# A change to a kernel

A Trainium2 kernel in Tile. Each change is traced through the code before it is run; then its result is given, and at the end why.

## The inputs

From the reference program:

~~~python
D_MODEL = 1024
BATCH = 1
SEQ = 256
DEPTH = 2
CHUNK = 128
EPS = 1e-6
A_GROUPS = 4
A_GROUP_DIM = 128
A_WIDTH = A_GROUPS * A_GROUP_DIM
B_HEADS = 4
B_KEY_DIM = 64
B_VAL_DIM = 128
B_QK_WIDTH = B_HEADS * B_KEY_DIM
B_V_WIDTH = B_HEADS * B_VAL_DIM
B_GATE_RANK = 16
B_GATE_NORMALIZER = 16.0
EVEN_SPLITS = (A_WIDTH, A_WIDTH, B_QK_WIDTH, B_QK_WIDTH, B_GATE_RANK, B_V_WIDTH, B_V_WIDTH)
EVEN_IN = sum(EVEN_SPLITS)
EVEN_MIX_WIDTH = A_WIDTH + B_V_WIDTH
C_HEADS = 16
C_HEAD_DIM = 64
C_WIDTH = C_HEADS * C_HEAD_DIM
ODD_SPLITS = (C_WIDTH, C_WIDTH, C_WIDTH, C_WIDTH, C_HEADS)
ODD_IN = sum(ODD_SPLITS)
D_FF_DENSE = 2816
N_EXPERTS = 8
TOP_K = 2
D_FF_EXPERT = 3584
N_EVEN = (DEPTH + 1) // 2
N_ODD = DEPTH // 2
kernel_name = "hybrid_gmlp_gla_fox_moe_trunk"
_drawn_inputs = setup_inputs
def setup_inputs(seed: int = 0) -> dict:
    key = jax.random.key(seed)
    ks = iter(jax.random.split(key, 32))
    f32 = jnp.float32
    def nrm(shape, scale):
        return jax.random.normal(next(ks), shape, f32) * scale
    def gain(shape):
        return 1.0 + 0.05 * jax.random.normal(next(ks), shape, f32)
    d = D_MODEL
    return {
        "x": jax.random.normal(next(ks), (BATCH, SEQ, d), f32),
        "even_norm_mix": gain((N_EVEN, d)),
        "even_w_in": nrm((N_EVEN, d, EVEN_IN), d ** -0.5),
        "even_gate_up": nrm((N_EVEN, B_GATE_RANK, B_QK_WIDTH), B_GATE_RANK ** -0.5),
        "even_gate_bias": nrm((N_EVEN, B_QK_WIDTH), 0.1),
        "even_w_s": nrm((N_EVEN, A_GROUPS, CHUNK, CHUNK), CHUNK ** -0.5),
        "even_b_s": 1.0 + 0.1 * jax.random.normal(next(ks), (N_EVEN, A_GROUPS, CHUNK), f32),
        "even_ln_g": gain((N_EVEN, A_WIDTH)),
        "even_ln_b": nrm((N_EVEN, A_WIDTH), 0.02),
        "even_head_g": gain((N_EVEN, B_HEADS, B_VAL_DIM)),
        "even_w_o": nrm((N_EVEN, EVEN_MIX_WIDTH, d), EVEN_MIX_WIDTH ** -0.5),
        "even_norm_ffn": gain((N_EVEN, d)),
        "even_ffn_w1": nrm((N_EVEN, d, D_FF_DENSE), d ** -0.5),
        "even_ffn_w3": nrm((N_EVEN, d, D_FF_DENSE), d ** -0.5),
        "even_ffn_w2": nrm((N_EVEN, D_FF_DENSE, d), D_FF_DENSE ** -0.5),
        "odd_norm_mix": gain((N_ODD, d)),
        "odd_w_in": nrm((N_ODD, d, ODD_IN), d ** -0.5),
        "odd_forget_bias": 2.0 + 0.5 * jax.random.normal(next(ks), (N_ODD, C_HEADS), f32),
        "odd_q_g": gain((N_ODD, C_HEAD_DIM)),
        "odd_k_g": gain((N_ODD, C_HEAD_DIM)),
        "odd_w_o": nrm((N_ODD, C_WIDTH, d), C_WIDTH ** -0.5),
        "odd_norm_ffn": gain((N_ODD, d)),
        "odd_router": nrm((N_ODD, d, N_EXPERTS), d ** -0.5),
        "odd_exp_w1": nrm((N_ODD, N_EXPERTS, d, D_FF_EXPERT), d ** -0.5),
        "odd_exp_w3": nrm((N_ODD, N_EXPERTS, d, D_FF_EXPERT), d ** -0.5),
        "odd_exp_w2": nrm((N_ODD, N_EXPERTS, D_FF_EXPERT, d), D_FF_EXPERT ** -0.5),
        "final_norm": gain((d,)),
    }
def setup_inputs(seed=0):
    import zlib
    import numpy as np
    out = dict(_drawn_inputs(seed))
    spreads = {}
    factors = {'even_ln_b': 3.491, 'odd_q_g': 4.599, 'odd_k_g': 4.676}
    for name, (base, spread) in spreads.items():
        noise = np.random.default_rng([zlib.crc32(name.encode()), seed]).standard_normal(out[name].shape)
        drawn = base * np.exp(spread * noise) if base else spread * noise
        out[name] = __import__('jax').numpy.asarray(drawn.astype(out[name].dtype))
    for name, factor in factors.items():
        out[name] = (out[name] * factor).astype(out[name].dtype)
    return out
~~~

## The kernel

This version passes the check below. Parts that the changes do not touch are left out, as marked.

~~~python
import numpy as np
from contextlib import ExitStack
import concourse.bass as bass
import concourse.tile as tile
from concourse import mybir
from concourse.bass import ds
F32 = mybir.dt.float32
F32R = mybir.dt.float32r
BF16 = mybir.dt.bfloat16
U32 = mybir.dt.uint32
I32 = mybir.dt.int32
AF = mybir.ActivationFunctionType
OP = mybir.AluOpType
AX = mybir.AxisListType
D = 1024
EPS = 1e-6
RAW_A, RAW_B, SPB = 5, 9, 4
SP_EVEN, SP_FFN = 1, 1
ND = 4
AT = (7, 12)
NT = ((), (0, 2))
RAW_ORDER = (7, 0, 2, 1, 3, 6, 4, 5, 8)
LEVELS = (64, 32, 16, 8, 4, 2, 1)
C_TRI, C_STRICT, C_ONES, C_IOTA, C_EI, C_N = 0, 128, 256, 384, 512, 520
E_U, E_LM, E_N = 0, 1152, 1152 + 448
def shape_constants():
# ... lines 27 to 34 left out
    for i, m in enumerate(LEVELS):
        b = (t // (2 * m)) * 2 * m + m - 1
        u[i if i < 4 else i + 1] = np.where(t > b, (p > b) & (p <= t), (p > t) & (p <= b))
        s = p
        r = np.arange(64)[None, :]
        tt = (r // m) * 2 * m + m + r % m
# ... lines 41 to 47 left out
def body(tc, A, out):
    nc = tc.nc
    V, S, T, G = nc.vector, nc.scalar, nc.tensor, nc.gpsimd
    ctx = ExitStack()
    with ctx:
        perm = ctx.enter_context(tc.tile_pool(name="perm", bufs=1))
        rawp = ctx.enter_context(tc.tile_pool(name="rawp", bufs=RAW_A))
        sp = ctx.enter_context(tc.tile_pool(name="sp", bufs=SPB))
        sm = ctx.enter_context(tc.tile_pool(name="sm", bufs=2))
        psum = ctx.enter_context(tc.tile_pool(name="psum", bufs=1, space=bass.MemoryType.PSUM))
        def P_mm():
            return psum.tile([128, 512], F32, name="mm", tag="mm", bufs=4)
        def P_tr():
            return psum.tile([128, 512], F32, name="tr", tag="tr", bufs=2)
        def P_y():
            return psum.tile([128, 512], F32, name="y", tag="y", bufs=2)
        big = ctx.enter_context(tc.tile_pool(name="big", bufs=1))
        x = perm.tile([128, 2, D], F32, name="x")
        xsrc = A["x"].rearrange("o (a p) d -> p (o a) d", p=128)
        ident = perm.tile([128, 128], F32, name="ident")
# ... lines 68 to 70 left out
        nhalf = perm.tile([128, 16], F32, name="nhalf")
        G.memset(nhalf, -0.5)
        cst = perm.tile([128, C_N], F32, name="cst")
        rr = perm.tile([128, 8, 8], F32, name="rr")
        small = perm.tile([128, 3], F32, name="small")
# ... lines 76 to 79 left out
        def bcast(ap, n):
            return bass.AP(tensor=ap.tensor, offset=ap.offset, ap=[[0, 128], [1, n]])
        def gain(ap, eng=None):
            g = sm.tile([128, D], F32, name="gain", tag="gain", bufs=1)
            (eng or nc.gpsimd).dma_start(g, bcast(ap, D))
            return g
        gains = []
        class Slot:
            def __init__(self, pool, tag):
                self.pool, self.tag = pool, tag
            def tile(self, shape, dtype, name, tag):
                return self.pool.tile(shape, dtype, name=name, tag=self.tag)
        raws = [rawp] * RAW_A
        count, once = [0], {}
        def raw_tile(k, n):
            src = once.pop(count[0], None)
            if src is None:
                src = raws[count[0] % len(raws)]
                count[0] += 1
            r = src.tile([128, 2048], F32, name="raw", tag="raw")
            return r[:, :k * n].rearrange("p (k n) -> p k n", k=k)
        def load(ap, fine=False):
            k, n = ap.shape[1], ap.shape[2]
            step = min(k, 2048 // n)
            res = []
            for k0 in range(0, k, step):
                r = raw_tile(step, n)
                m = 1 if fine else step
                for j in range(0, step, m):
                    nc.sync.dma_start(r[:, j:j + m], ap[:, k0 + j:k0 + j + m])
                res.append(r)
            return res
        def whole():
            return tuple(sp.tile([128, 1024], F32R, name=n, tag=n) for n in ("wh", "wl"))
        def extra(pool, tag):
            def pair():
                t = pool.tile([128, 2, 1024], F32R, name="w", tag=tag)
                return t[:, 0], t[:, 1]
            return pair
        pairs, turn_of = [], [0]
        def phase(*more):
            pairs[:] = [whole] * SPB + list(more)
            turn_of[0] = 0
        def pair():
            turn_of[0] += 1
            return pairs[(turn_of[0] - 1) % len(pairs)]()
# ... lines 126 to 139 left out
        def mm3(ps, a, w, start, stop):
            T.matmul(ps, a[0], w[0], start=start, stop=False)
            T.matmul(ps, a[0], w[1], start=False, stop=False)
            mm_last[:] = [T.matmul(ps, a[1], w[0], start=False, stop=stop).ins]
        mm_last = []
        def wcols(ap, c0, n):
            return ap[:, c0:c0 + n].rearrange("(k p) n -> p k n", p=128)
        def rstd_of(ss, n, scale):
            m = sm.tile([128, 16], F32, name="m", tag="ms")
            V.tensor_scalar(m[:, :n], ss, scale, EPS, op0=OP.mult, op1=OP.add)
            r = sm.tile([128, 16], F32, name="r", tag="rstd")
            G.tensor_tensor(r[:, :n], m[:, :n], nhalf[:, :n], op=OP.pow)
            return r
        def rstd_log(ss, n, scale):
            m = sm.tile([128, 16], F32, name="m", tag="ms")[:, :n]
            V.tensor_scalar(m, ss, scale, EPS, op0=OP.mult, op1=OP.add)
            r = sm.tile([128, 16], F32, name="r", tag="rstd")
# ... lines 157 to 159 left out
            t = sm.tile([128, 16], F32, name="t", tag="rt")[:, :n]
# ... lines 161 to 164 left out
            return r
        def to_T(src, n, dst_h, dst_l, d0):
            pt = P_tr()
            for j in range(n):
                T.transpose(pt[:, j * 128:(j + 1) * 128], src[:, j * 128:(j + 1) * 128], ident)
            pv = pt[:, :n * 128].rearrange("p (j t) -> p j t", j=n)
            hv, lv = dst_h[:, d0:d0 + n], dst_l[:, d0:d0 + n]
            a = S.activation(hv, pv, AF.Copy)
            return a, V.tensor_sub(lv, pv, hv.bitcast(F32))
        def rms(tt, g, after=None, h=None):
            if h is None:
                h = sm.tile([128, D], F32, name="h", tag="h")
            ss = sm.tile([128, 1], F32, name="ss", tag="ss")
            S.activation(h, x[:, tt], AF.Square, accum_out=ss)
            if after is None:
                r = rstd_of(ss, 1, 1.0 / D)
            else:
                with tc.issue_after(after.ins):
                    r = rstd_of(ss, 1, 1.0 / D)
            for c in range(2):
                cs = slice(c * 512, (c + 1) * 512)
                yield c, h, V.scalar_tensor_tensor(h[:, cs], x[:, tt, cs], r[:, 0:1], g[:, cs],
                                                   op0=OP.mult, op1=OP.mult)
        def norm_T(g):
            hh = perm.tile([128, 8, 256], F32R, name="hTh", tag="hTh")
            hl = perm.tile([128, 8, 256], F32R, name="hTl", tag="hTl")
            after = None
            for tt in range(2):
                ts = slice(tt * 128, (tt + 1) * 128)
                for half, h, after in rms(tt, g, after):
                    if not mm_last:
                        to_T(h[:, half * 512:(half + 1) * 512], 4, hh[:, :, ts], hl[:, :, ts], half * 4)
                yield hh, hl
                if mm_last:
                    with tc.issue_after(mm_last[-1]):
                        for half in range(2):
                            to_T(h[:, half * 512:(half + 1) * 512], 4, hh[:, :, ts], hl[:, :, ts], half * 4)
                yield hh, hl
        def tsl(a, k, tt):
            return (a[0][:, k, tt * 128:(tt + 1) * 128], a[1][:, k, tt * 128:(tt + 1) * 128])
        later = []
        def flush():
            while later:
                later.pop(0)()
        def proj_g(aT, src, sink, n=512, tt_outer=False):
            w = split(load(src))
            K = len(w)
            ps = [P_mm(), P_mm()]
            if tt_outer:
                order = [(k, tt) for tt in range(2) for k in range(K)]
            else:
                order = [(k, tt) for k in range(K) for tt in range(2)]
            for i, (k, tt) in enumerate(order):
                mm3(ps[tt][:, :n], tsl(aT, k, tt), w[k], k == 0, k == K - 1)
                if k == K - 1:
                    sink(tt, ps[tt][:, :n])
                if i == 5:
                    flush()
                yield
        def proj_T_g(aT, rs, sink, nb=4):
            w = split(rs)
            ps = [P_mm() for _ in range(nb)]
            for k in range(8):
                for j in range(nb):
                    wh, wl = (w[k][i][:, j * 128:(j + 1) * 128] for i in range(2))
                    o = ps[j][:, :256]
                    T.matmul(o, wh, aT[0][:, k], start=k == 0, stop=False)
                    T.matmul(o, wh, aT[1][:, k], start=False, stop=False)
                    T.matmul(o, wl, aT[0][:, k], start=False, stop=k == 7)
                    if k == 7:
                        sink(j, o)
                    if j % 2 == 1:
                        yield
        def drain(g):
            for _ in g:
                pass
        def weave(mains, side):
            wait = 0
            for m in mains:
                for _ in m:
                    while side is not None and wait <= 0:
                        wait = next(side, None)
                        if wait is None:
                            side = None
                    wait = (wait or 0) - 1
            if side is not None:
                drain(side)
        def proj(*a, **k):
            drain(proj_g(*a, **k))
        def proj_T(*a, **k):
            drain(proj_T_g(*a, **k))
        def logsig(pool, dst, z, n, bias=0.0):
            p = z.shape[0]
            a = pool.tile([p, n], F32, name="lsa") if hasattr(pool, "tile") else pool[:, 0]
            S.activation(a, z, AF.Abs, bias=bias)
            S.activation(a, a, AF.Exp, scale=-1.0)
            S.activation(a, a, AF.Ln, bias=1.0)
            if isinstance(bias, float):
                V.scalar_tensor_tensor(dst, z, 0.0, a, op0=OP.min, op1=OP.subtract)
            else:
                b = pool[:, 1]
                V.tensor_scalar(b, z, bias, 0.0, op0=OP.add, op1=OP.min)
                V.tensor_sub(dst, b, a)
        def add_x(tt, c0, n, ps):
            V.tensor_add(x[:, tt, c0:c0 + n], x[:, tt, c0:c0 + n], ps)
        def out_proj(mixT, src, norm):
            for c in range(2):
                g = proj_g(mixT, wcols(src, c * 512, 512),
                           lambda tt, ps, c=c: add_x(tt, c * 512, 512, ps), tt_outer=True)
                for i, _ in enumerate(g):
                    if c == 1 and i in AT:
                        next(norm)
            return next(norm, None)
        last_silu = None
        def gated(ps1, ps3, n, pool=None):
            nonlocal last_silu
            s1 = (pool or sm).tile([128, 512], F32, name="s1", tag="s1", bufs=2)[:, :n]
            last_silu = S.activation(s1, ps1, AF.Silu)
            V.tensor_mul(s1, ps3, s1)
            return s1
        def dense_ffn(aT, fp, norm0, norm):
            w1, w3, w2 = (A[f"even_ffn_w{i}"][0] for i in (1, 3, 2))
            F = w1.shape[1]
            fs = [(0, F % 512)] * (F % 512 > 0) + [(f0, 512) for f0 in range(F % 512, F, 512)]
            def turn(s1, n):
                res = []
                for tt in range(2):
                    fh = fp.tile([128, 4, 128], F32R, name="fh", tag="fh", bufs=2)
                    fl = fp.tile([128, 4, 128], F32R, name="fl", tag="fl", bufs=2)
                    to_T(s1[tt], n // 128, fh, fl, 0)
                    res.append((fh, fl))
                return res
            def down(f0, n, fT, norm=None):
                w = split(load(w2[f0:f0 + n].rearrange("(k p) n -> p k n", p=128)))
                K = n // 128
                for tt in range(2):
                    y = [P_y(), P_y()]
                    for k in range(K):
                        for c in range(2):
                            mm3(y[c], (fT[tt][0][:, k], fT[tt][1][:, k]),
                                tuple(q[:, c * 512:(c + 1) * 512] for q in w[k]), k == 0, k == K - 1)
                        if norm is not None and k in NT[tt]:
                            hT = next(norm)
                    for c in range(2):
                        add_x(tt, c * 512, 512, y[c])
                if norm is not None:
                    return next(norm)
            prev = None
            for i, (f0, n) in enumerate(fs):
                p1, p3 = {}, {}
                g1 = proj_g(aT, wcols(w1, f0, n), p1.__setitem__, n, tt_outer=i == 0)
                g3 = proj_g(aT, wcols(w3, f0, n), p3.__setitem__, n, tt_outer=i == 0)
                for _ in range(9 if i else 8):
                    next(g1)
                if i == 0:
                    for _ in range(8):
                        next(g3)
                    next(norm0)
                if prev is not None:
                    fT = turn(prev[0], prev[2])
                drain(g1)
                if prev is not None:
                    down(prev[1], prev[2], fT)
                drain(g3)
                prev = ([gated(p1[tt], p3[tt], n, fp) for tt in range(2)], f0, n)
            return down(prev[1], prev[2], turn(prev[0], prev[2]), norm)
        def even_mixer(mx):
            win = A["even_w_in"][0]
            nc.sync.dma_start(x[:, 0], xsrc[:, 0])
            g = gain(A["even_norm_mix"], nc.sync)
            nc.sync.dma_start(x[:, 1], xsrc[:, 1])
            rg = load(wcols(win, 1536, 128))
            rq = load(wcols(win, 1024, 512))
            gu = mx.tile([17, 256], F32, name="gu")
            nc.sync.dma_start(gu[0:16], A["even_gate_up"][0])
            nc.sync.dma_start(gu[16:17], A["even_gate_bias"])
            cse = mx.tile([128, E_N], F32, name="cse", tag="cse")
            nc.sync.dma_start(cse, A["cse"])
            lng = mx.tile([128, 512], F32, name="lng")
            nc.sync.dma_start(lng, bcast(A["even_ln_g"], 512))
            lnb = mx.tile([128, 512], F32, name="lnb")
            nc.sync.dma_start(lnb, bcast(A["even_ln_b"], 512))
            ws = mx.tile([128, 4, 128], F32, name="ws")
            bs = mx.tile([128, 4, 128], F32, name="bs")
            hg = mx.tile([128, 512], F32, name="hg")
            *_, hT = norm_T(g)
            gains.append(gain(A["even_norm_ffn"]))
            qT = mx.tile([128, 2, 256], F32, name="qT")
            kT = mx.tile([128, 2, 256], F32, name="kT")
            def sink_qk(j, ps):
                if j < 2:
                    S.activation(qT[:, j], ps, AF.Copy, scale=0.125)
                else:
                    S.activation(kT[:, j - 2], ps, AF.Copy)
            glT = mx.tile([32, 256], F32, name="glT")
# ... lines 360 to 364 left out
            lah = mx.tile([128, 2, 256], F32R, name="lah")
            lal = mx.tile([128, 2, 256], F32R, name="lal")
# ... lines 367 to 370 left out
            la = mx.tile([128, 512], F32, name="la")
# ... lines 372 to 374 left out
            um = mx.tile([128, 9, 128], F32R, name="um", tag="um")
            S.activation(um, cse[:, E_U:E_U + 1152].rearrange("p (u t) -> p u t", u=9), AF.Copy)
            lmask = mx.tile([128, 7, 64], I32, name="lmask")
# ... lines 378 to 385 left out
            vb = mx.tile([128, 2, 512], F32, name="vb")
            aT = mx.tile([128, 2, 2, 2, 128], F32, name="aT")
            st = mx.tile([128, 2, 256], F32, name="state")
            sog = mx.tile([128, 2, 512], F32, name="sog")
            vn = mx.tile([128, 2, 512], F32, name="vn")
            po, ro = {}, {}
            def linear_attention():
                E0 = big.tile([128, 4, 2, 2, 128], F32, name="E0", tag="b0")
                E1 = big.tile([128, 3, 2, 2, 128], F32, name="E1", tag="b1")
                KD = mx.tile([128, 2, 128], F32, name="KD")
                CU = mx.tile([128, 2, 128], F32, name="CU")
# ... lines 397 to 432 left out
                kd = mx.tile([128, 256], F32, name="kd")
                V.tensor_copy(kd, pt[:, :256])
                yield 1
                for i, m in enumerate(LEVELS):
                    W = mx.tile([128, 2, 2, 128], F32, name="W", tag="W", bufs=2)
                    def lv(ap):
                        return ap.rearrange("p a (n w m) -> p (a n) w m", w=2, m=m)
# ... lines 440 to 473 left out
                for c in range(2):
# ... lines 475 to 484 left out
                    sq = sm.tile([128, 512], F32, name="sqo", tag="h")
                    S.activation(sq, po[c], AF.Square)
                    ss = sm.tile([128, 4], F32, name="sso", tag="sso")
# ... lines 488 to 490 left out
            def sink_v(tt, ps):
                gv = sm.tile([128, 512], F32, name="gv", tag="s1", bufs=2)
                S.activation(gv, ps, AF.Gelu_apprx_tanh)
                sta = sm.tile([128, 6], F32, name="sta", tag="st")
                V.bn_stats(sta, gv)
                mv = sm.tile([128, 2], F32, name="mv", tag="mv")
                V.bn_aggr(mv, sta)
                r = rstd_of(mv[:, 1:2], 1, 1.0)
                V.tensor_scalar(gv, gv, mv[:, 0:1], r[:, 0:1], op0=OP.subtract, op1=OP.mult)
                V.tensor_mul(gv, gv, lng)
                V.tensor_add(vn[:, tt], gv, lnb)
            def sink_vb(tt, ps):
                S.activation(vb[:, tt], ps, AF.Copy)
                ro[tt, "vb"] = True
            uT = mx.tile([128, 4, 256], F32, name="uT", tag="cse")
            mix = {}
            def spatial():
                mix["h"] = big.tile([128, 8, 256], F32R, name="mTh", tag="b0")
                mix["l"] = big.tile([128, 8, 256], F32R, name="mTl", tag="b1")
                for c in range(2):
# ... lines 511 to 514 left out
                    a = sm.tile([128, 4, 128], F32, name="a", tag="s1", bufs=2)
# ... lines 516 to 521 left out
            def sink_og(tt, ps):
                S.activation(sog[:, tt], ps, AF.Silu)
                V.tensor_mul(sog[:, tt], sog[:, tt], hg)
            def mains():
                yield proj_g(hT, wcols(win, 512, 512), sink_v)
                G.affine_select(ws, ws, pattern=[[0, 4], [1, 128]], base=0, channel_multiplier=-1,
                                compare_op=OP.is_ge, fill=0.0)
                yield proj_g(hT, wcols(win, 1552, 512), sink_vb)
                yield proj_T_g(hT, load(wcols(win, 0, 512)),
                               lambda j, ps: S.activation(uT[:, j], ps, AF.Gelu_apprx_tanh))
                og = proj_g(hT, wcols(win, 2064, 512), sink_og, tt_outer=True)
                for i in range(2):
                    next(og)
                spatial()
                yield og
            weave(mains(), linear_attention())
            for c in range(2):
                ob = sm.tile([128, 512], F32, name="ob", tag="s1", bufs=2)
                for h in range(4):
                    V.scalar_tensor_tensor(ob[:, h * 128:(h + 1) * 128], po[c][:, h * 128:(h + 1) * 128],
                                           ro[c][:, h:h + 1], sog[:, c, h * 128:(h + 1) * 128],
                                           op0=OP.mult, op1=OP.mult)
                to_T(ob, 4, mix["h"][:, :, c * 128:(c + 1) * 128], mix["l"][:, :, c * 128:(c + 1) * 128], 4)
            return lambda norm: out_proj((mix["h"], mix["l"]), A["even_w_o"][0], norm)
        def odd_mixer(hT, norm, mx, slots, dram):
            win = A["odd_w_in"][0]
            fr = raw_tile(8, 128)
            V.memset(fr, 0.0)
            nc.gpsimd.dma_start(fr[:, :, 0:16], wcols(win, 4096, 16))
            gk = mx.tile([128, 1], F32, name="gk")
            V.tensor_scalar(gk, small[:, 0:1], small[:, 1:2], 0.125, op0=OP.mult, op1=OP.mult)
            gains.append(gain(A["odd_norm_ffn"]))
            qT = big.tile([128, 8, 256], F32, name="fqT", tag="b0")
            kT = big.tile([128, 8, 256], F32, name="fkT", tag="b1")
            def sink_qk(dst, scale, c):
                def f(tt, ps):
                    sq = sm.tile([128, 512], F32, name="sqh", tag="h")
                    S.activation(sq, ps, AF.Square)
                    ss = sm.tile([128, 8], F32, name="ssh", tag="sso")
                    V.tensor_reduce(ss, sq.rearrange("p (h d) -> p h d", h=8), axis=AX.X, op=OP.add)
                    r = rstd_log(ss, 8, 1.0 / 64)
                    n = sm.tile([128, 512], F32, name="qn", tag="s1", bufs=2)
                    V.tensor_mul(n.rearrange("p (h d) -> p h d", h=8),
                                 ps.rearrange("p (h d) -> p h d", h=8),
                                 r[:, 0:8, None].to_broadcast([128, 8, 64]))
                    def turn():
                        pt = P_tr()
                        for j in range(4):
                            T.transpose(pt[:, j * 128:(j + 1) * 128], n[:, j * 128:(j + 1) * 128], ident)
                        pv = pt.rearrange("p (j t) -> p j t", j=4)
                        dv = dst[:, c * 4:(c + 1) * 4, tt * 128:(tt + 1) * 128]
                        if scale is None:
                            S.activation(dv, pv, AF.Copy)
                        else:
                            V.tensor_scalar(dv, pv, scale, None, op0=OP.mult)
                    later.append(turn)
                return f
            g = proj_g(hT, wcols(win, 0, 512), sink_qk(qT, None, 0), tt_outer=True)
            for _ in range(8):
                next(g)
            next(norm)
            drain(g)
            tmp = slots[7].tile([128, 2048], F32, name="tmp", tag="raw")
            lsp = tmp[0:16, 0:1024].rearrange("p (a t) -> p a t", a=4)
            lfT, cT = lsp[:, 0], lsp[:, 1]
            lf, cn = (tmp[:, 1024 + 32 * i:1056 + 32 * i].rearrange("p (a h) -> p a h", a=2) for i in range(2))
            proj_T(hT, [fr], lambda j, ps: logsig(lsp[:, 2:4], lfT, ps[0:16], 256, small[0:16, 2:3]), nb=1)
            pt = P_tr()
            for tt in range(2):
# ... lines 591 to 593 left out
            pc = P_y()
            T.matmul(pc[:, 0:16], tri, lf[:, 0], start=True, stop=True)
            T.matmul(pc[:, 16:32], ones, lf[:, 0], start=True, stop=False)
            T.matmul(pc[:, 16:32], tri, lf[:, 1], start=False, stop=True)
            pd = P_y()
            T.matmul(pd[0:16, 0:128], lf[:, 0], tri, start=True, stop=True)
            T.matmul(pd[0:16, 128:256], lf[:, 0], ones, start=True, stop=False)
            T.matmul(pd[0:16, 128:256], lf[:, 1], tri, start=False, stop=True)
            V.tensor_copy(cn.rearrange("p a h -> p (a h)"), pc[:, 0:32])
            V.tensor_copy(cT, pd[0:16, 0:256])
            cd = dram.tile([16, 256], F32, name="cd")
            nc.gpsimd.dma_start(cd, cT)
            CB1 = [slots[i].tile([128, 8, 256], F32, name="CB1", tag="raw") for i in range(2)]
            CB0 = slots[2].tile([128, 2, 8, 128], F32, name="CB0", tag="raw")
# ... lines 608 to 616 left out
            v = slots[3].tile([128, 2, D], F32, name="v", tag="raw")
            def sink_vv(c):
                return lambda tt, ps: S.activation(v[:, tt, c * 512:(c + 1) * 512], ps, AF.Copy)
            proj(hT, wcols(win, 2048, 512), sink_vv(0))
            rs = mx.tile([128, 2, 16], F32, name="rs", tag="sel")
            oall = slots[4].tile([128, 2, D], F32, name="oall", tag="raw")
            lp = slots[6].tile([128, 4, 512], F32, name="lp", tag="raw")
            turns = [0, 0]
            def scores(tt, hs):
# ... lines 626 to 634 left out
                mx_ = sm.tile([128, 4], F32, name="mx", tag="mx")
# ... lines 636 to 639 left out
                nm = sm.tile([128, 4], F32, name="nm", tag="nm")
# ... lines 641 to 645 left out
            def turn_p(lg):
                pt = P_tr()
                for j in range(4):
                    T.transpose(pt[:, j * 128:(j + 1) * 128], lg[:, j * 128:(j + 1) * 128], ident)
                pT = lp[:, 2 + turns[1] % 2]
                turns[1] += 1
                V.tensor_copy(pT, pt)
                return pT
            def values(tt, hs, pT, po):
                for j, h in enumerate(hs):
                    for sb in range(tt + 1):
                        T.matmul(po[:, (h % 8) * 64:(h % 8 + 1) * 64],
                                 pT[:, (j * (tt + 1) + sb) * 128:(j * (tt + 1) + sb + 1) * 128],
                                 v[:, sb, h * 64:(h + 1) * 64], start=sb == 0, stop=sb == tt)
            pos_ = {}
            def attention(tt, hb, h0):
# ... lines 662 to 678 left out
                if h0 + 2 * nh == hb * 8 + 8:
                    ri = sm.tile([128, 8], F32, name="ri", tag="ri")
# ... lines 681 to 687 left out
            og = slots[5].tile([128, 2, D], F32, name="og", tag="raw")
            def sink_og(c):
                return lambda tt, ps: V.tensor_copy(og[:, tt, c * 512:(c + 1) * 512], ps)
            def finish(tt):
                S.activation(og[:, tt], og[:, tt], AF.Sigmoid)
                for c in range(2):
                    o = og[:, tt, c * 512:(c + 1) * 512]
                    V.tensor_mul(o, oall[:, tt, c * 512:(c + 1) * 512], o)
                    to_T(o, 4, mh[:, :, tt * 128:(tt + 1) * 128], ml[:, :, tt * 128:(tt + 1) * 128], 4 * c)
            weave([proj_g(hT, wcols(win, 3072, 512), sink_og(0))], attention(0, 1, 8))
            last = proj_g(hT, wcols(win, 3584, 512), sink_og(1), tt_outer=True)
            def head():
                for _ in range(8):
                    next(last)
                    yield
            weave([head()], attention(1, 1, 8))
            weave([last], attention(1, 1, 12))
            mh = big.tile([128, 8, 256], F32R, name="fmh", tag="b0")
            ml = big.tile([128, 8, 256], F32R, name="fml", tag="b1")
            for tt in range(2):
                finish(tt)
            return lambda: out_proj((mh, ml), A["odd_w_o"][0], iter([None] * 3))
        def moe(mp):
            ew1, ew3, ew2 = (A[f"odd_exp_w{i}"][0] for i in (1, 3, 2))
            FC = ew1.shape[2] // 512
            def w_of(e, f):
                return (wcols(ew1[e], f * 512, 512), wcols(ew3[e], f * 512, 512),
                        ew2[e, f * 512:(f + 1) * 512].rearrange("(k p) n -> p k n", p=128))
            cb = cst[:, C_TRI:C_TRI + 128].bitcast(BF16)
            V.tensor_copy(cb, cst[:, C_STRICT:C_STRICT + 256])
            rw = sm.tile([128, 8, 16], F32R, name="rw", tag="s1", bufs=2)
            S.activation(rw[:, :, 0:8], rr, AF.Copy)
            V.tensor_sub(rw[:, :, 8:16], rr, rw[:, :, 0:8].bitcast(F32))
            hn = [sm.tile([128, D], F32, name="hn", tag="h") for _ in range(2)]
            iota_e = cst[:, C_EI:C_EI + 8]
            lg = mp.tile([128, 2, 8], F32, name="lgt")
            v8 = mp.tile([128, 2, 8], F32, name="v8")
            i8 = mp.tile([128, 2, 8], U32, name="i8")
            f8 = mp.tile([128, 2, 2], F32, name="f8")
            oh = mp.tile([128, 2, 8], F32, name="oh")
            mask = mp.tile([128, 2, 8], F32, name="mask")
            maskb = mp.tile([128, 2, 8], BF16, name="maskb")
            pos = mp.tile([128, 2, 8], F32, name="pos")
# ... lines 731 to 735 left out
            def q(op, /, *a, **k):
                with ExitStack() as st:
                    for i in queue.values():
                        st.enter_context(tc.issue_after(i))
                    r = op(*a, **k)
                queue[r.ins.engine] = r.ins
                return r
            hT = (perm.tile([128, 8, 256], F32R, name="hTh", tag="hTh"),
                  perm.tile([128, 8, 256], F32R, name="hTl", tag="hTl"))
            ss = mp.tile([128, 2, 2], F32, name="ss2")
            rs = mp.tile([128, 2], F32, name="rs2")
            pt, pl = {}, {}
            w1 = []
            def half(c):
                return slice(c * 512, (c + 1) * 512)
            def square(tt, c):
                q(S.activation, hn[tt][:, half(c)], x[:, tt, half(c)], AF.Square,
                  accum_out=ss[:, tt, c:c + 1])
            def rstd(tt):
                q(V.tensor_tensor, rs[:, tt:tt + 1], ss[:, tt, 0:1], ss[:, tt, 1:2], op=OP.add)
                q(V.tensor_scalar, rs[:, tt:tt + 1], rs[:, tt:tt + 1], 1.0 / D, EPS,
                  op0=OP.mult, op1=OP.add)
                q(G.tensor_tensor, rs[:, tt:tt + 1], rs[:, tt:tt + 1], nhalf[:, 0:1], op=OP.pow)
            def scale(tt, c):
                q(V.scalar_tensor_tensor, hn[tt][:, half(c)], x[:, tt, half(c)], rs[:, tt:tt + 1],
                  gains[2][:, half(c)], op0=OP.mult, op1=OP.mult)
            def turn_h(tt, c):
                pt[tt, c] = P_tr()
                for j in range(4):
                    q(T.transpose, pt[tt, c][:, j * 128:(j + 1) * 128],
                      hn[tt][:, (c * 4 + j) * 128:(c * 4 + j + 1) * 128], ident)
            def hi_h(tt, c):
                q(S.activation, hT[0][:, c * 4:c * 4 + 4, tt * 128:(tt + 1) * 128],
                  pt[tt, c].rearrange("p (j t) -> p j t", j=4), AF.Copy)
            def lo_h(tt, c):
                ts = slice(tt * 128, (tt + 1) * 128)
                q(V.tensor_sub, hT[1][:, c * 4:c * 4 + 4, ts],
                  pt[tt, c].rearrange("p (j t) -> p j t", j=4),
                  hT[0][:, c * 4:c * 4 + 4, ts].bitcast(F32))
            def hi_w(i):
                wh = sp.tile([128, 1024], F32R, name="wh", tag="wh").rearrange("p (k n) -> p k n", k=2)
                wl = sp.tile([128, 1024], F32R, name="wl", tag="wl").rearrange("p (k n) -> p k n", k=2)
                q(S.activation, wh, l1[i // 2][:, (i % 2) * 2:(i % 2) * 2 + 2], AF.Copy)
                w1.append((wh, wl))
            def lo_w(i):
                for j in range(2):
                    q(V.tensor_sub, w1[i][1][:, j], l1[i // 2][:, (i % 2) * 2 + j], w1[i][0][:, j].bitcast(F32))
            def route(tt, c):
                if c == 0:
                    pl[tt] = P_mm()[:, 0:16]
                for k in range(4 * c, 4 * c + 4):
                    a = tsl(hT, k, tt)
                    q(T.matmul, pl[tt], a[0], rw[:, k], start=k == 0, stop=False)
                    q(T.matmul, pl[tt], a[1], rw[:, k], start=False, stop=k == 7)
            def top(tt):
                yield q(V.tensor_reduce, lg[:, tt], pl[tt].rearrange("p (a e) -> p e a", a=2),
                        axis=AX.X, op=OP.add)
                yield q(V.max, v8[:, tt], lg[:, tt])
                yield q(V.max_index, i8[:, tt], v8[:, tt], lg[:, tt])
                yield q(V.tensor_copy, f8[:, tt], i8[:, tt, 0:2])
                yield q(V.tensor_scalar, oh[:, tt], iota_e, f8[:, tt, 0:1], None, op0=OP.is_equal)
                yield q(V.scalar_tensor_tensor, maskb[:, tt], iota_e, f8[:, tt, 1:2], oh[:, tt],
                        op0=OP.is_equal, op1=OP.add)
            def place(tt):
                if tt:
                    q(T.matmul, pp[1][:, 0:8], cb[:, 128:256], maskb[:, 0], start=True, stop=False)
                q(T.matmul, pp[tt][:, 0:8], cb[:, 0:128], maskb[:, tt], start=tt == 0, stop=True)
            def select(tt):
                yield q(V.scalar_tensor_tensor, mask[:, tt], iota_e, f8[:, tt, 1:2], oh[:, tt],
                        op0=OP.is_equal, op1=OP.add)
                yield q(V.scalar_tensor_tensor, pos[:, tt], pp[tt][:, 0:8], 1.0, mask[:, tt],
                        op0=OP.add, op1=OP.mult)
                yield q(V.tensor_scalar, sel0[:, tt], iota, pos[:, tt, 0:1], None, op0=OP.is_equal)
            def collect(c):
                pt["x", c] = P_tr()
                for j in range(4):
                    k = c * 4 + j
                    for tt in range(2):
                        q(T.matmul, pt["x", c][:, j * 128:(j + 1) * 128],
                          hn[tt][:, k * 128:(k + 1) * 128], sel0[:, tt].bitcast(F32),
                          start=tt == 0, stop=tt == 1)
            def dense(tt, i):
                if i == 0:
                    pl["d", tt] = P_mm()
                for k in range(ND):
                    a, w = tsl(hT, k, tt), [v[:, k % 2] for v in w1[k // 2]]
                    q(T.matmul, pl["d", tt], a[i == 1], w[i == 2], start=i + k == 0,
                      stop=i == 2 and k == ND - 1)
            def hi_d(tt):
                q(S.activation, fs[:, tt], pl["d", tt], AF.Copy)
            def hi_x(c):
                q(S.activation, xb[0][:, c * 4:c * 4 + 4, 0:128],
                  pt["x", c].rearrange("p (j t) -> p j t", j=4), AF.Copy)
            def lo_x(c):
                q(V.tensor_sub, xb[1][:, c * 4:c * 4 + 4, 0:128],
                  pt["x", c].rearrange("p (j t) -> p j t", j=4),
                  xb[0][:, c * 4:c * 4 + 4, 0:128].bitcast(F32))
            ex = mp.tile([128, 2], F32, name="ex")
            def odds():
                q(V.tensor_sub, ex, v8[:, :, 1], v8[:, :, 0])
                q(S.activation, ex, ex, AF.Exp)
            sel0 = mp.tile([128, 2, 128], F32R, name="sel", tag="sel")
# ... lines 838 to 853 left out
            fs = big.tile([128, 2, 512], F32, name="fs", tag="b0")
# ... lines 855 to 862 left out
            xb = (perm.tile([128, 8, 256], F32R, name="xbh", tag="hTh"),
                  perm.tile([128, 8, 256], F32R, name="xbl", tag="hTl"))
# ... lines 865 to 868 left out
            def gates():
                w1 = mp.tile([128, 2], F32, name="w1")
# ... lines 871 to 873 left out
                gt = mp.tile([128, 2, 8], F32, name="gt")
# ... lines 875 to 884 left out
                cmax = mp.tile([128, 1], F32, name="cmax")
                q(V.tensor_reduce, cmax, pc, axis=AX.X, op=OP.max)
                q(V.tensor_copy, cint, cmax)
            gs = mp.tile([128, 2, 8, 2], F32R, name="gs")
            cint = mp.tile([128, 1], I32, name="cint")
            hp, xps = [], []
            def part(tt):
                if tt:
                    hi = sm.tile([128, D], F32R, name="hi", tag="h")
                    lo = mp.tile([128, D], F32R, name="lo")
                else:
                    t = mp.tile([128, 2, D], F32R, name="hl", tag="hl")
                    hi, lo = t[:, 0], t[:, 1]
                q(S.activation, hi, hn[tt], AF.Copy)
                q(V.tensor_sub, lo, hn[tt], hi.bitcast(F32))
                hp.append((hi, lo))
            def side_of(par):
                return [b[:, :, par * 128:(par + 1) * 128] for b in xb]
            def gather(posms, iota, par):
                n = len(posms)
                sel = mp.tile([128, 2, 256], F32R, name="sel", tag="sel")
# ... lines 906 to 911 left out
                if n == 2 and not xps:
                    xps.append(sm.tile([128, 8, 128], F32, name="xp", tag="h"))
# ... lines 914 to 930 left out
            def second(sels, xp, par):
                xh, xl = side_of(par)
                for c in range(2):
                    ks = slice(c * 4, c * 4 + 4)
                    q(S.activation, xh[:, ks], xp[:, ks], AF.Copy)
                    q(V.tensor_sub, xl[:, ks], xp[:, ks], xh[:, ks].bitcast(F32))
                    yield xh, xl, sels[1:], None
            def back(sel, gate, res):
# ... lines 939 to 944 left out
                sT = mp.tile([128, 256], F32R, name="sT", tag="sT", bufs=2)
                q(S.activation, sT, pb[:, 0:256], AF.Copy)
                gv = mp.tile([128, 1], F32, name="gv1", tag="gv1", bufs=2)
# ... lines 948 to 950 left out
            def scatter(y, sT, gv):
                yb = big.tile([128, 2, D], F32R, name="yb", tag="b0")
# ... lines 953 to 966 left out
            def experts(es, w_of, posm, gate, iota, first=False):
# ... lines 968 to 977 left out
                def ahead():
                    while state["split"] < min(len(seq), state["mm"] + SPB):
# ... lines 980 to 986 left out
                        wh = sp.tile([128, 1024], F32R, name="wh", tag="wh").rearrange("p (k n) -> p k n", k=m)
                        wl = sp.tile([128, 1024], F32R, name="wl", tag="wl").rearrange("p (k n) -> p k n", k=m)
# ... lines 989 to 1019 left out
                for i in range(n + 1):
                    def downs(st, fT):
                        nonlocal y, side
                        f = steps[st][1]
                        if f == 0:
                            y = [P_y(), P_y()]
                        for j in range(4):
                            quarter("B", st, j, y, fT, f == 0 and j == 0, f == FC - 1 and j == 3)
                            yield j
                            ahead()
                        if f == FC - 1 and st < n - 1:
                            side = scatter(y, *prev[1][0])
# ... lines 1032 to 1056 left out
                    s1 = sm.tile([128, 512], F32, name="s1", tag="s1", bufs=2)
# ... lines 1058 to 1095 left out
            def turn(s1, dst=None):
                if dst is None:
                    t = sm.tile([128, 2, 4, 128], F32R, name="fT", tag="gain", bufs=1)
                    dst = t[:, 0], t[:, 1]
                pf = P_tr()
                for j in range(4):
                    q(T.transpose, pf[:, j * 128:(j + 1) * 128], s1[:, j * 128:(j + 1) * 128], ident)
                pv = pf.rearrange("p (j t) -> p j t", j=4)
                q(S.activation, dst[0], pv, AF.Copy)
                q(V.tensor_sub, dst[1], pv, dst[0].bitcast(F32))
                return dst
            def close(y, sT, gv):
# ... lines 1108 to 1110 left out
                yb = big.tile([128, 2, D], F32R, name="yb", tag="b0")
# ... lines 1112 to 1121 left out
                def plus(tt, c):
                    q(V.tensor_add, x[:, tt, half(c)], x[:, tt, half(c)], ps[tt, c])
                    q(S.activation, hf[:, tt, half(c)], x[:, tt, half(c)], AF.Square,
                      accum_out=ss[:, tt, c:c + 1])
                def put(tt, c):
                    q(V.scalar_tensor_tensor, hf[:, tt, half(c)], x[:, tt, half(c)], rs[:, tt:tt + 1],
                      g[:, half(c)], op0=OP.mult, op1=OP.mult)
                    nc.sync.dma_start(osrc[:, tt, half(c)], hf[:, tt, half(c)])
# ... lines 1130 to 1133 left out
            with tc.If(over > 128):
                iota2 = cst[:, C_ONES:C_ONES + 128]
                V.tensor_scalar(iota2, iota, 128.0, None, op0=OP.add)
                with tc.For_i(0, 8, 1) as ei:
                    queue.clear()
                    pe = mp.tile([128, 2, 1], F32, name="pe")
                    V.tensor_scalar(pe, pos[:, :, ds(ei, 1)], 1.0, None, op0=OP.mult)
                    ge = mp.tile([128, 2, 2], F32R, name="ge")
                    V.tensor_scalar(ge, gs[:, :, ds(ei, 1)].rearrange("p a e n -> p a (e n)").bitcast(F32),
                                    1.0, None, op0=OP.mult)
                    def w_dyn(e, f):
                        a1, a3 = (w[ds(ei, 1), :, f * 512:(f + 1) * 512].rearrange(
                            "e (k p) n -> p (e k) n", p=128) for w in (ew1, ew3))
                        return a1, a3, ew2[ds(ei, 1), f * 512:(f + 1) * 512].rearrange(
                            "e (k p) n -> p (e k) n", p=128)
# ... lines 1149 to 1151 left out
        def final():
            g = raw_tile(1, D)[:, 0]
            nc.sync.dma_start(g, bcast(A["final_norm"], D))
            hf = raw_tile(2, D)
            after = None
            for tt in range(2):
                for c, h, after in rms(tt, g, after, hf[:, tt]):
                    cs = slice(c * 512, (c + 1) * 512)
                    nc.sync.dma_start(osrc[:, tt, cs], h[:, cs])
        with tc.tile_pool(name="mx", bufs=1) as mx:
            phase(*[extra(mx, f"w{i}") for i in range(SP_EVEN)])
            out_even = even_mixer(mx)
        with tc.tile_pool(name="fp", bufs=1) as fp:
            phase(*[extra(fp, f"w{i}") for i in range(SP_FFN)])
            norm0 = norm_T(gains[0])
            hT = out_even(norm0)
            gains.append(gain(A["odd_norm_mix"]))
            norm1 = norm_T(gains[1])
            hT = dense_ffn(hT, fp, norm0, norm1)
        with tc.tile_pool(name="mp", bufs=1) as mp, tc.tile_pool(name="rawq", bufs=1) as rawq, \
                tc.tile_pool(name="dram", bufs=1, space=bass.MemoryType.DRAM) as dram:
            slots = [Slot(rawq, f"r{i}") for i in range(RAW_B)]
            phase(extra(rawq, "r8"))
            with tc.issue_after(last_silu.ins):
                pre = S.preload_act_table_set("natural_log_exp_and_others")
            with tc.issue_after(pre.ins):
                odd_mixer(hT, norm1, mp, slots, dram)()
            raws[:] = [slots[i] for i in RAW_ORDER[:3]] + [rawp] * 3 + [slots[i] for i in RAW_ORDER[3:6]] + \
                [rawp] * 2 + [slots[i] for i in RAW_ORDER[6:]] + [Slot(big, "b1")]
            count[0] = 0
            once[5] = Slot(mp, "hl")
            moe(mp)
def kernel(**inputs):
    import concourse.bacc as _bacc
    from concourse.bass_utils import run_bass_kernel_spmd as _run
    nc = _bacc.Bacc("TRN2", target_bir_lowering=False, num_devices=1,
                     dynamic_dma_scratch_size=2048)
    arrays, aps = {}, {}
# ... lines 1190 to 1194 left out
    small[:, 0] = np.tile(inputs["odd_q_g"][0], 2)
    small[:, 1] = np.tile(inputs["odd_k_g"][0], 2)
# ... lines 1197 to 1199 left out
    for n, a in arrays.items():
        aps[n] = nc.dram_tensor(n, a.shape, F32, kind="ExternalInput").ap()
# ... lines 1202 to 1204 left out
    o = nc.dram_tensor("out", (1, 256, 1024), F32, kind="ExternalOutput").ap()
# ... lines 1206 to 1210 left out
~~~

## The check

Each version is built for the chip and then run in the instruction-level simulator with its race detector on. The run must end, and the outputs must be finite and agree with the reference within bounds. A version can fail by a data race, a semaphore race, a deadlock, NaN or inf, wrong values, a read of memory that it has not written, or a refusal by the build. The simulator fills memory that was never written with NaN and refuses most reads of bytes that still belong to an earlier tile. Tile gives a tile its slot at its first write; tiles of one tag take their slots in the order in which the code first writes them, while other ready work may be reordered; a deadlock over slots is found when the kernel is built.

## Change 1, to the kernel above

~~~diff
--- before.py
+++ after.py
@@ -17,8 +17,7 @@
 RAW_A, RAW_B, SPB = 5, 9, 4
 SP_EVEN, SP_FFN = 1, 1
 ND = 4
-AT = (7, 12)
-NT = ((), (0, 2))
+AT = 7
 RAW_ORDER = (7, 0, 2, 1, 3, 6, 4, 5, 8)
 LEVELS = (64, 32, 16, 8, 4, 2, 1)
 C_TRI, C_STRICT, C_ONES, C_IOTA, C_EI, C_N = 0, 128, 256, 384, 512, 520
@@ -140,8 +139,7 @@
         def mm3(ps, a, w, start, stop):
             T.matmul(ps, a[0], w[0], start=start, stop=False)
             T.matmul(ps, a[0], w[1], start=False, stop=False)
-            mm_last[:] = [T.matmul(ps, a[1], w[0], start=False, stop=stop).ins]
-        mm_last = []
+            T.matmul(ps, a[1], w[0], start=False, stop=stop)
         def wcols(ap, c0, n):
             return ap[:, c0:c0 + n].rearrange("(k p) n -> p k n", p=128)
         def rstd_of(ss, n, scale):
@@ -192,13 +190,7 @@
             for tt in range(2):
                 ts = slice(tt * 128, (tt + 1) * 128)
                 for half, h, after in rms(tt, g, after):
-                    if not mm_last:
-                        to_T(h[:, half * 512:(half + 1) * 512], 4, hh[:, :, ts], hl[:, :, ts], half * 4)
-                yield hh, hl
-                if mm_last:
-                    with tc.issue_after(mm_last[-1]):
-                        for half in range(2):
-                            to_T(h[:, half * 512:(half + 1) * 512], 4, hh[:, :, ts], hl[:, :, ts], half * 4)
+                    to_T(h[:, half * 512:(half + 1) * 512], 4, hh[:, :, ts], hl[:, :, ts], half * 4)
                 yield hh, hl
         def tsl(a, k, tt):
             return (a[0][:, k, tt * 128:(tt + 1) * 128], a[1][:, k, tt * 128:(tt + 1) * 128])
@@ -218,7 +210,7 @@
                 mm3(ps[tt][:, :n], tsl(aT, k, tt), w[k], k == 0, k == K - 1)
                 if k == K - 1:
                     sink(tt, ps[tt][:, :n])
-                if i == 5:
+                if i == 9:
                     flush()
                 yield
         def proj_T_g(aT, rs, sink, nb=4):
@@ -272,7 +264,7 @@
                 g = proj_g(mixT, wcols(src, c * 512, 512),
                            lambda tt, ps, c=c: add_x(tt, c * 512, 512, ps), tt_outer=True)
                 for i, _ in enumerate(g):
-                    if c == 1 and i in AT:
+                    if c == 1 and i == AT:
                         next(norm)
             return next(norm, None)
         last_silu = None
@@ -282,7 +274,7 @@
             last_silu = S.activation(s1, ps1, AF.Silu)
             V.tensor_mul(s1, ps3, s1)
             return s1
-        def dense_ffn(aT, fp, norm0, norm):
+        def dense_ffn(aT, fp, norm):
             w1, w3, w2 = (A[f"even_ffn_w{i}"][0] for i in (1, 3, 2))
             F = w1.shape[1]
             fs = [(0, F % 512)] * (F % 512 > 0) + [(f0, 512) for f0 in range(F % 512, F, 512)]
@@ -303,12 +295,11 @@
                         for c in range(2):
                             mm3(y[c], (fT[tt][0][:, k], fT[tt][1][:, k]),
                                 tuple(q[:, c * 512:(c + 1) * 512] for q in w[k]), k == 0, k == K - 1)
-                        if norm is not None and k in NT[tt]:
-                            hT = next(norm)
                     for c in range(2):
                         add_x(tt, c * 512, 512, y[c])
-                if norm is not None:
-                    return next(norm)
+                    if norm is not None:
+                        hT = next(norm)
+                return hT if norm is not None else None
             prev = None
             for i, (f0, n) in enumerate(fs):
                 p1, p3 = {}, {}
@@ -319,7 +310,6 @@
                 if i == 0:
                     for _ in range(8):
                         next(g3)
-                    next(norm0)
                 if prev is not None:
                     fT = turn(prev[0], prev[2])
                 drain(g1)
@@ -543,7 +533,7 @@
                                            op0=OP.mult, op1=OP.mult)
                 to_T(ob, 4, mix["h"][:, :, c * 128:(c + 1) * 128], mix["l"][:, :, c * 128:(c + 1) * 128], 4)
             return lambda norm: out_proj((mix["h"], mix["l"]), A["even_w_o"][0], norm)
-        def odd_mixer(hT, norm, mx, slots, dram):
+        def odd_mixer(hT, mx, slots, dram):
             win = A["odd_w_in"][0]
             fr = raw_tile(8, 128)
             V.memset(fr, 0.0)
@@ -576,11 +566,7 @@
                             V.tensor_scalar(dv, pv, scale, None, op0=OP.mult)
                     later.append(turn)
                 return f
-            g = proj_g(hT, wcols(win, 0, 512), sink_qk(qT, None, 0), tt_outer=True)
-            for _ in range(8):
-                next(g)
-            next(norm)
-            drain(g)
+            proj(hT, wcols(win, 0, 512), sink_qk(qT, None, 0), tt_outer=True)
             tmp = slots[7].tile([128, 2048], F32, name="tmp", tag="raw")
             lsp = tmp[0:16, 0:1024].rearrange("p (a t) -> p a t", a=4)
             lfT, cT = lsp[:, 0], lsp[:, 1]
@@ -706,7 +692,7 @@
             ml = big.tile([128, 8, 256], F32R, name="fml", tag="b1")
             for tt in range(2):
                 finish(tt)
-            return lambda: out_proj((mh, ml), A["odd_w_o"][0], iter([None] * 3))
+            return lambda: out_proj((mh, ml), A["odd_w_o"][0], iter([None, None]))
         def moe(mp):
             ew1, ew3, ew2 = (A[f"odd_exp_w{i}"][0] for i in (1, 3, 2))
             FC = ew1.shape[2] // 512
@@ -1163,11 +1149,9 @@
             out_even = even_mixer(mx)
         with tc.tile_pool(name="fp", bufs=1) as fp:
             phase(*[extra(fp, f"w{i}") for i in range(SP_FFN)])
-            norm0 = norm_T(gains[0])
-            hT = out_even(norm0)
+            hT = out_even(norm_T(gains[0]))
             gains.append(gain(A["odd_norm_mix"]))
-            norm1 = norm_T(gains[1])
-            hT = dense_ffn(hT, fp, norm0, norm1)
+            hT = dense_ffn(hT, fp, norm_T(gains[1]))
         with tc.tile_pool(name="mp", bufs=1) as mp, tc.tile_pool(name="rawq", bufs=1) as rawq, \
                 tc.tile_pool(name="dram", bufs=1, space=bass.MemoryType.DRAM) as dram:
             slots = [Slot(rawq, f"r{i}") for i in range(RAW_B)]
@@ -1175,7 +1159,7 @@
             with tc.issue_after(last_silu.ins):
                 pre = S.preload_act_table_set("natural_log_exp_and_others")
             with tc.issue_after(pre.ins):
-                odd_mixer(hT, norm1, mp, slots, dram)()
+                odd_mixer(hT, mp, slots, dram)()
             raws[:] = [slots[i] for i in RAW_ORDER[:3]] + [rawp] * 3 + [slots[i] for i in RAW_ORDER[3:6]] + \
                 [rawp] * 2 + [slots[i] for i in RAW_ORDER[6:]] + [Slot(big, "b1")]
             count[0] = 0
~~~

### Trace

**Step 1, the hunks in order.**
- Constants: `AT` goes from `(7, 12)` to the integer 7; `NT` is deleted.
- `mm3`: `mm_last` and its recording go; the three matmuls keep their operands and flags.
- `norm_T`: `to_T` runs inside the `rms` loop; one yield per `tt` replaces two. Touches hTh/hTl (perm, one slot), h (sm, two slots), tr PSUM.
- `proj_g`: `flush()` moves from step 5 to step 9. Touches `later`, s1, tr, qT/kT.
- `out_proj`: `i in AT` becomes `i == AT`.
- `dense_ffn`: loses `norm0`; `down` calls `next(norm)` after each `tt`; `next(norm0)` goes.
- `odd_mixer`: loses `norm`; its first projection is a plain `proj(..., tt_outer=True)`.
- Its final iterator shrinks to two entries; the callers at the bottom match.

**Step 2, names.** Does any printed line still use a removed name? `AT` is used once, as `i == AT`. `NT`, `mm_last`, `norm0` and `norm1` have no remaining printed use. The calls `dense_ffn(hT, fp, norm_T(gains[1]))` and `odd_mixer(hT, mp, slots, dram)` match the new signatures. `split` is left out and is not guessed at. No printed use is left dangling.

**Step 3, yields of `norm_T` against its consumers.** Two yields now exist, one for each `tt`, each after both halves are transposed.
- In `even_mixer`, `*_, hT = norm_T(g)` exhausts the generator: the first pair goes to `*_`, the second to `hT`. Both name the same tiles, fully written.
- In `out_proj`, K = 8, and tt_outer order gives i = 0..7 for tt 0 and 8..15 for tt 1. With c = 1, i = 7 is k = 7 of tt 0, and `sink` runs before the `yield`. Hence `add_x(0, 512, 512, ps)` is traced before `next(norm)`. The c = 0 half was added in the previous projection, so x[:, 0] is complete when `rms` squares it. After i = 15 has added x[:, 1, 512:1024], `return next(norm, None)` runs tt = 1 and returns the pair. That is two advances for two yields; None cannot be returned.
- For the odd mixer, `iter([None, None])` gives one element at i = 7 and one at the return. No StopIteration arises.

**Step 4, `down` with a norm.** The last call has n = 512, K = 4. At tt = 0, k = 0..3 fills y[0] and y[1]; two `add_x` complete x[:, 0, :]; `next(norm)` normalises tt 0. At tt = 1 the same happens for x[:, 1, :], and the second pair becomes `hT`. Earlier calls pass `norm=None` and return None, which is ignored. Does tt 0's norm read an x row with pending additions? Every earlier `down` was traced in order and x row 0 receives no later addition in this FFN, so the value is final.

**Step 5, can hTh/hTl deadlock?** They have one slot each. The second pair is first written at the `next(norm)` in `out_even`. Readers of the first pair are the even projections, all drained before `out_even` exists. The third pair is first written in the final `down`. Readers of the second are g1 and g3, and `drain(g3)` ended the last trip. So each new pair waits only on instructions written earlier. Removing `next(norm0)` loses nothing: all of tt 1 is already written before g1's ninth step could read it.

**Step 6, h, tr and gain slots.** Each `rms` takes one h of two slots; its reading transposes now follow immediately. `to_T` uses one tr tile per half, four over two slots, each emptied by `S.activation` and `V.tensor_sub` of the same call. The third therefore waits on earlier instructions only. gain has one slot: gains[0] is last read inside `out_even`, before `gain(A["odd_norm_mix"])`; gains[1] is last read in the final `down`, before `gain(A["odd_norm_ffn"])`. No slot wait points forward.

**Step 7, the ordering edges.** `issue_after(after.ins)` puts `rstd_of` of tt 1 behind the last scaling instruction of tt 0 on the Vector queue. That instruction depends on x row 0 only, never on tt 1. No cycle forms. The removed `issue_after(mm_last[-1])` only delayed transposes; the data dependencies remain tracked, so its absence is a timing matter.

**Step 8, `flush` at i = 9 against the s1 slots.** Could a new `n` need a slot whose `turn` is not yet written? `later` is empty on entering the odd mixer, since only `sink_qk` fills it. First projection, tt_outer: i = 7 makes n1 (slot 0) and queues its turn; i = 9 transposes n1 into qT; i = 15 makes n2 (slot 1) and queues its turn. `proj_T` does not flush. The k projection in lines 608 to 616 is left out.
- With the default order in it, i = 9 flushes what is queued, and sinks at 14 and 15 take n3 and n4 after both old readers are written.
- With tt_outer in it, i = 7 takes n3 on n1's freed slot, and i = 9 flushes n2 and n3.

A default projection followed by a tt_outer one would place n5's write before n3's turn in the code. Even then those transposes need only n3, ident and a tr slot, and none of them needs n5. No cycle is shown.

**Step 9, are qT and kT complete before attention?** The last queued turns must be traced before `scores`. `proj(hT, wcols(win, 2048, 512), sink_vv(0))` has 16 steps, so i = 9 occurs and flushes everything queued by then. `scores` and `attention` calls come later in the code. The early turn1 first-writes fqT on b0, whose previous tile mTh was last read by the even `out_proj`, already written. This closes for the turns queued by then.

**Step 10, PSUM and engine rules.** `mm3` keeps start at k = 0 and stop at k = K - 1. The Trainium skill's PSUM page says a first matmul clears bits over a whole bank and quadrant; each ps, y and tr tile is [128, 512] fp32, one full bank, so an interleaved transpose in another bank cannot clear a group's bits. Transposes write fp32 in runs of 128, and no new operand kind or engine appears.

**Step 11, activation tables.** The tt 1 copies now precede `preload_act_table_set`, which is ordered behind `last_silu`. A Copy is, per the Trainium skill's ScalarE page, present in every set, so the earlier position is harmless.

**Step 12, forecast.** No fault was found. The riskiest new access is the moved flush, where turns share two s1 slots; the 16-step `sink_vv(0)` projection closes completeness for the turns queued by then, while the omitted projections leave a small doubt. Values are computed by the same operations in the same precision. The version is expected to pass.

Verdict before the run: it passes the check (chance of passing: 95 in 100).

### Result

The version passed the check.

## Why change 1 passed

A near version read memory that it had not written, or went out of bounds:

~~~text
RuntimeError: Attempt to read data for sbuf tensor hTh_2498 (id: 349) accessed memory that's potentially conflicting with
  - hTh_1074 (line 189, 
~~~

From that version to this one (the hunks that bear on the fault; 9 others are left out):

~~~diff
--- before.py
+++ after.py
@@ -18,6 +18,5 @@
 SP_EVEN, SP_FFN = 1, 1
 ND = 4
-AT = (7, 13)
-NT = ((), (0, 0))
+AT = 7
 RAW_ORDER = (7, 0, 2, 1, 3, 6, 4, 5, 8)
 LEVELS = (64, 32, 16, 8, 4, 2, 1)
@@ -193,11 +191,5 @@
                 ts = slice(tt * 128, (tt + 1) * 128)
                 for half, h, after in rms(tt, g, after):
-                    if not mm_last:
-                        to_T(h[:, half * 512:(half + 1) * 512], 4, hh[:, :, ts], hl[:, :, ts], half * 4)
-                yield hh, hl
-                if mm_last:
-                    with tc.issue_after(mm_last[-1]):
-                        for half in range(2):
-                            to_T(h[:, half * 512:(half + 1) * 512], 4, hh[:, :, ts], hl[:, :, ts], half * 4)
+                    to_T(h[:, half * 512:(half + 1) * 512], 4, hh[:, :, ts], hl[:, :, ts], half * 4)
                 yield hh, hl
         def tsl(a, k, tt):
@@ -304,10 +296,9 @@
                             mm3(y[c], (fT[tt][0][:, k], fT[tt][1][:, k]),
                                 tuple(q[:, c * 512:(c + 1) * 512] for q in w[k]), k == 0, k == K - 1)
-                        if norm is not None and k in NT[tt]:
-                            hT = next(norm)
                     for c in range(2):
                         add_x(tt, c * 512, 512, y[c])
-                if norm is not None:
-                    return next(norm)
+                    if norm is not None:
+                        hT = next(norm)
+                return hT if norm is not None else None
             prev = None
             for i, (f0, n) in enumerate(fs):
@@ -577,9 +567,5 @@
                     later.append(turn)
                 return f
-            g = proj_g(hT, wcols(win, 0, 512), sink_qk(qT, None, 0), tt_outer=True)
-            for _ in range(8):
-                next(g)
-            next(norm)
-            drain(g)
+            proj(hT, wcols(win, 0, 512), sink_qk(qT, None, 0), tt_outer=True)
             tmp = slots[7].tile([128, 2048], F32, name="tmp", tag="raw")
             lsp = tmp[0:16, 0:1024].rearrange("p (a t) -> p a t", a=4)
~~~

The count of advances must equal the count of yields, so that every token half is written before it is read. Here `norm_T` yields once per `tt`, with both `to_T` calls before `yield hh, hl`. `down` advances it once per `tt`, after both `add_x`. Two advances meet two yields, so both halves are written before `hT` goes to the odd mixer.

The near version cut `norm_T` into four pieces: rms 0, turn 0, rms 1, turn 1. Its `NT = ((), (0, 0))` was tested by `k in NT[tt]`. Membership fires once at k = 0, however often 0 is listed. `down` thus advanced twice (with `return next(norm)`) and the odd mixer a third time, which ran rms 1. The turn for tt 1 never ran. Step 8 of the first odd projection then reads `hT[:, :, 128:256]`, bytes still belonging to the earlier tile. The message names `hTh_2498` and `hTh_1074`; that these are the odd mixer's and the FFN's pair is likely, not printed. The first kernel's `(0, 2)` gave three advances in `down` (with `return next(norm)`), four in all with the odd mixer's.

The deciding rule is the code's own count; the refusal is the message's.

On a chip. No chip run of this version is shown, and a pass in the simulator leaves that open.

The trace in hindsight. Steps 3 and 4 decided it, counting two advances against two yields in `out_proj` and `down`. A false step: 7, "depends on x row 0 only"; the scaling instruction also reads `r` and the gain `g`. Its conclusion stands, since neither depends on tt 1. Step 12 ranks the moved flush as riskiest, but the near failure was a missing advance, already closed in step 4. Step 8 rested on the omitted k projection; the result settles, in the simulator, that the moved flush is harmless there.

To carry over. When a change alters how many pieces a generator yields, count its yields against every `next` on it across all callers, and remember that `k in (0, 0)` fires once.
